# A change to a kernel

A Trainium2 kernel in raw Bass. Each change is traced through the code before it is run; then its result is given, and at the end why.

## The inputs

From the reference program:

~~~python
D_MODEL = 1024
BATCH = 1
SEQ = 512
DEPTH = 1
N_HEADS = 8
HEAD_DIM = 64
N_KV_GROUPS = 2
HEADS_PER_GROUP = N_HEADS // N_KV_GROUPS
ATTN_WIDTH = N_HEADS * HEAD_DIM
KV_WIDTH = N_KV_GROUPS * HEAD_DIM
CMP_BLOCK = 32
CMP_STRIDE = 16
CMP_HIDDEN = 128
SEL_BLOCK = 64
SEL_TOP = 16
WINDOW = 512
Q_CHUNK = 64
FORCE_BONUS = 1.0e4
NEG_INF = -1.0e30
CONV_CH = 512
CONV_WIDTH = 31
FFN_DIM = 2816
FFN_CONV_WIDTH = 3
NORM_EPS = 1e-6
IN_SIZES = (ATTN_WIDTH, KV_WIDTH, KV_WIDTH, KV_WIDTH, KV_WIDTH, KV_WIDTH, KV_WIDTH,
            3 * N_HEADS, 2 * CONV_CH, 2 * D_MODEL)
N_IN = sum(IN_SIZES)
MIX_WIDTH = D_MODEL
ATTN_HEAD_DIM = 64
ATTN_WIDTH_2 = MIX_WIDTH // 2
ATTN_HEADS = ATTN_WIDTH_2 // ATTN_HEAD_DIM
ATTN_KV_HEADS = ATTN_HEADS // 4
ATTN_KV_WIDTH = ATTN_KV_HEADS * ATTN_HEAD_DIM
WINDOW_2 = 128
ATTN_BLOCK = 128
HGRN_KEY_DIM = 128
HGRN_WIDTH = MIX_WIDTH - ATTN_WIDTH_2
HGRN_HEADS = HGRN_WIDTH // HGRN_KEY_DIM
HGRN_VAL_DIM = HGRN_WIDTH // HGRN_HEADS
N_MOD = 6
def setup_inputs(seed=0):
    out = dict(first_inputs(seed))
    for name, value in second_inputs(seed + 1).items():
        if name != "x":
            out[name + "_2"] = value
    return out
def setup_inputs(seed=0):
    import zlib
    import numpy as np
    out = dict(_drawn_inputs(seed))
    spreads = {}
    factors = {'cmp_pe_k': 8.0,
     'cmp_pe_v': 2.763,
     'conv_dw_b': 3.592,
     'conv_ln_g': 2.725,
     'conv_ln_b': 7.485,
     'ffn_dw_b': 3.975,
     'mix_norm_g_2': 4.079,
     'b_in_2': 3.925,
     'attn_sinks_2': 64.0,
     'attn_out_g_2': 23.265,
     'hgrn_lb_logits_2': 8.0,
     'hgrn_out_g_2': 7.863,
     'ffn_norm_g_2': 3.659,
     'conv_b_2': 26.377}
    for name, (base, spread) in spreads.items():
        noise = np.random.default_rng([zlib.crc32(name.encode()), seed]).standard_normal(out[name].shape)
        drawn = base * np.exp(spread * noise) if base else spread * noise
        out[name] = __import__('jax').numpy.asarray(drawn.astype(out[name].dtype))
    for name, factor in factors.items():
        out[name] = (out[name] * factor).astype(out[name].dtype)
    return out
~~~

## The kernel

This version passes the check below. Parts that the changes do not touch are left out, as marked.

~~~python
import itertools
import numpy as np
import concourse.bass as bass
from concourse import mybir
from contextlib import ExitStack
F32 = mybir.dt.float32
F32R = mybir.dt.float32r
U8 = mybir.dt.uint8
ALU = mybir.AluOpType
ACT = mybir.ActivationFunctionType
AX = mybir.AxisListType
P = 128
D = 1024
T = 512
KD = D // P
QT = T // P
HEADS = 8
DH = 64
PAIRS = HEADS // 2
CMP_BLOCK, CMP_STRIDE = 32, 16
NCMP = (T - CMP_BLOCK) // CMP_STRIDE + 1
# ... lines 22 to 30 left out
SCALE = DH ** -0.5
# ... lines 32 to 34 left out
S_U, S_CMP, S_K, S_V, S_Q, S_MERGE = 0, 8, 10, 12, 14, 18
# ... lines 36 to 41 left out
GELU_C = 0.7978845608028654
# ... lines 43 to 76 left out
    bank, freed = {}, {}
# ... lines 78 to 80 left out
        freed[s] = (who, count[who])
# ... lines 82 to 120 left out
def build(nc, a, out):
    where, n_small = small_rows()
    BANK, FREED = evacuations()
    NSM = (n_small + P - 1) // P
    ctx = ExitStack()
    with ctx:
# ... lines 127 to 160 left out
        stat = sb("stat", [P, 64])
# ... lines 162 to 168 left out
        qT = sb("qT", [P, PAIRS, T])
        kT = sb("kT", [P, 2, T])
# ... lines 171 to 181 left out
        cbias = sb("cbias", [P, QT * HEADS, 32])
        cp = sb("cp", [P, QT * HEADS, 32])
        w2 = sb("w2", [P, 2, DH])
        hc = sb("hc", [P, 3, 2, 2, 32])
        kcT = sb("kcT", [P, 32])
# ... lines 187 to 242 left out
        ps = [nc.alloc_psum_tensor(f"ps{i}", [P, 512], F32) for i in range(8)]
        raw_in = [sem(f"raw_in{i}") for i in range(2)]
        hi_done, lo_done, tile_done = sem("hi_done"), sem("lo_done"), sem("tile_done")
        freed = {"act": sem("freed_by_act"), "dve": sem("freed_by_dve")}
# ... lines 247 to 260 left out
        hid_done, hid_copied, gelu_parts, gelu_done = (
            sem("hid_done"), sem("hid_copied"), sem("gelu_parts"), sem("gelu_done"))
        cmp_kv_done, cmp_kv_copied = sem("cmp_kv_done"), sem("cmp_kv_copied")
        wg_split_hi, wg_split, gate_done, gate_ready = sem("wg_split_hi"), sem("wg_split"), sem("gate_done"), sem("gate_ready")
        sig_ready, cbias_ready = sem("sig_ready"), sem("cbias_ready")
        cqk_done, cx_ready, cexp_done, cp_ready = sem("cqk_done"), sem("cx_ready"), sem("cexp_done"), sem("cp_ready")
        hbias_ready, qk_done, scores_ready, exp_done, p_ready = (
            sem("hbias_ready"), sem("qk_done"), sem("scores_ready"), sem("exp_done"), sem("p_ready"))
        pc_turned, ps_turned, pw_turned = sem("pc_turned"), sem("ps_turned"), sem("pw_turned")
        pc_copied, ps_copied, pw_copied = sem("pc_copied"), sem("ps_copied"), sem("pw_copied")
        pv_done, o_copied = sem("pv_done"), sem("o_copied")
# ... lines 272 to 301 left out
        act_chain, dve_chain, pool_chain = sem("act_chain"), sem("dve_chain"), sem("pool_chain")
# ... lines 303 to 381 left out
        def x_ready(eng, norm, k):
            s = {2: S_DOWN + k // 2 * 6 + 4 + k % 2, 5: S_DOWN2 + k // 2 * 6 + 4 + k % 2}[norm]
            eng.wait_ge(freed["dve"], FREED[s][1])
# ... lines 385 to 394 left out
        SUM_COLS = [slice(64 + 4 * half, 68 + 4 * half) for half in range(2)]
        ROOT_COLS = [slice(40 + 8 * half, 44 + 8 * half) for half in range(2)]
        INVERSE_COLS = [slice(44 + 8 * half, 48 + 8 * half) for half in range(2)]
        SUMS_ADDED = 2 * SQUARES2 - 1
        def square2_of(q):
            k = q if q < KD else q - 2
            cols = slice(0, T) if q < 6 else COLS[q // KD]
            return k, cols, rstd[:, :] if q == 0 else hn[:, q % 2, cols]
        def square_of(q):
            k = q if q < KD else q - 4
            cols = slice(0, T) if q < 4 else COLS[q // KD]
# ... lines 406 to 408 left out
        def normed_tile(norm, k):
            return hn[:, k % 2, :] if norm == 3 else (hn, sq)[k // 2 % 2][:, k % 2, :]
        def lo_ready(eng, norm, k):
            eng.wait_ge(n_lo[k % 2], (LO_BASE[norm] + k) // 2 + 1)
        SUMS1, INVERSE1 = slice(40, 40 + QT), slice(44, 44 + QT)
# ... lines 414 to 420 stand in the diff
            flat = rows[:, :, :]
            def put(name, rows_ap, c0=0, c1=P, n=None):
                at, n = where[name][0], n or where[name][1]
                done = 0
                while done < n:
# ... lines 426 to 479 left out
        def hgrn_pool(pool, lo):
# ... lines 481 to 496 left out
            def gated_head(hd):
                pool.wait_ge(r_sq, hd + 1)
                pool.wait_ge(freed["act"], FREED[S_GH + hd][1])
# ... lines 500 to 533 left out
        def _(sp):
# ... lines 535 to 551 left out
            sp.dma_start(sinks[:, 0, :], a["attn_sinks_2"].to_broadcast([P, HEADS])).then_inc(misc_loaded, 16)
# ... lines 553 to 609 left out
        def _(pool):
            chain = [0]
            def link(ins):
                chain[0] += 1
                ins.then_inc(pool_chain, 1)
                pool.wait_ge(pool_chain, chain[0])
# ... lines 616 to 637 left out
            def lo(s, slot=None, count=None):
# ... lines 639 to 642 left out
                pool.tensor_tensor(w_lo[slot % 4][:, 0:nk, :], part[:, :, slot % 2 * P:(slot % 2 + 1) * P],
                                   w_hi[slot % 4][:, 0:nk, :].bitcast(F32), ALU.subtract).then_inc(lo_done, 1)
            def norm_lo(norm, ks=range(1, KD, 2)):
                for k in ks:
                    pool.wait_ge(n_hi, HN_BASE[norm] + k + 1)
                    pool.tensor_tensor(h_lo[:, k, :], normed_tile(norm, k), h_hi[:, k, :].bitcast(F32),
                                       ALU.subtract).then_inc(n_lo[1], 1)
# ... lines 650 to 673 left out
        def _(act):
            chain = [0]
            def link(ins):
                chain[0] += 1
                ins.then_inc(act_chain, 1)
                act.wait_ge(act_chain, chain[0])
            def hi(s):
                if s >= S_END:
                    return
                u = s // 2
                act.wait_ge(raw_in[u % 2], RAW_COUNT[u])
                if s >= 4:
                    act.wait_ge(tile_done, s - 3)
                nk = DEPTH_OF[s]
                part = raw[u % 2][:, 0:nk * 256].rearrange("p (k n) -> p k n", k=nk)
                act.activation(w_hi[s % 4][:, 0:nk, :], part[:, :, s % 2 * P:(s % 2 + 1) * P],
                               ACT.Copy).then_inc(hi_done, 1)
            def evac(s, dst, func=ACT.Copy, src=None, **kw):
                act.wait_ge(tile_done, s + 1)
                act.activation(dst, ps[BANK[s]][:, :] if src is None else src, func, **kw).then_inc(freed["act"], 1)
# ... lines 694 to 702 left out
            def root(norm):
                act.wait_ge(summed, SUM_BASE[norm] + KD)
                act.activation(rstd[:, :], ps[7][:, :], ACT.Sqrt, scale=1.0 / D, bias=eps_t[:, 0:1]).then_inc(rooted, 1)
            def half_square(b, q):
# ... lines 707 to 709 left out
                else:
                    act.wait_ge(freed["dve"], FREED[SPLIT_FROM[b] + k][1])
# ... lines 712 to 767 left out
            act.activation(stat[:, SUMS1], stat[:, SUMS1], ACT.Sqrt, scale=1.0 / D, bias=eps_t[:, 0:1]).then_inc(rooted, 1)
# ... lines 769 to 781 left out
            act.activation(nq_bias[:, :], col("bq", 0, PAIRS), ACT.Copy, scale=-SCALE).then_inc(cond_ready, 1)
# ... lines 783 to 785 left out
            for h in range(HEADS):
                g, i = divmod(h, PAIRS)
                dst = cbias[:, g * 16:(g + 1) * 16, :].rearrange("p (t i) n -> p t i n", i=PAIRS)[:, :, i, :]
                act.activation(dst, cdist[:, :, :], ACT.Copy, scale=SLOPES[h]).then_inc(cbias_ready, 1)
# ... lines 790 to 793 left out
            for s in range(S_U, S_CMP):
                if s:
                    hi(s + 4)
                if s % 4 >= 2:
                    j = s // 4 * 2 + s % 2
                    if j >= 2:
                        act.wait_ge(freed["dve"], FREED[s - 6][1])
                    act.wait_ge(tile_done, s + 1)
                    act.activation(sgt[j % 2], ps[BANK[s]][:, :], ACT.Sigmoid).then_inc(freed["act"], 1)
            for s in range(S_CMP, S_K):
                hi(s + 4)
            for s in range(S_K, S_Q):
                hi(s + 4)
                evac(s, kT[:, s - S_K, :] if s < S_V else sq[:, s - S_V, :])
            act.wait_ge(gate_done, 1)
            act.wait_ge(freed["dve"], FREED[S_U + 4][1])
            act.activation(hn[0:24, 0, :], ps[5][0:24, :], ACT.Sigmoid).then_inc(gate_ready, 1)
            for n in range(2):
# ... lines 812 to 823 stand in the diff
            def head_bias(i):
                if i >= 2:
                    act.wait_ge(scores_ready, 4 * QT * (i - 1))
                elif i:
                    act.wait_ge(sig_turned, 1)
                    act.wait_ge(hid_turned, 1)
                for g in range(2):
                    act.activation(hbias[i % 2][g], dist[:, :], ACT.Copy, scale=SLOPES[i + 4 * g]).then_inc(hbias_ready, 1)
            def exponentials(j):
                for g in range(2):
                    act.wait_ge(scores_ready, 2 * j + g + 1)
# ... lines 835 to 844 stand in the diff
                if j < NI:
                    i, t, b = ITEMS1[j]
                    if (t, b) == (0, 0) and i + 1 < PAIRS:
                        head_bias(i + 1)
                    if j:
                        exponentials(j)
# ... lines 851 to 861 stand in the diff
                        act.wait_ge(pv_done, m - 1)
                    act.wait_ge(ps_turned, m + 1)
                    act.activation(pT[:, m % 2, 0, 0:L], ps[6][:, 0:L], ACT.Copy).then_inc(ps_copied, 1)
                if j < NI and j % 2 == 0:
                    hi(S_MERGE + j // 2 + 4)
                    if j >= 2:
                        s = S_MERGE + j // 2 - 1
                        evac(s, mg[:, s - S_MERGE, :], ACT.Tanh, scale=0.5)
# ... lines 870 to 873 left out
                if j == NI + 1:
                    evac(S_ATTN - 1, mg[:, 2 * KD - 1, :], ACT.Tanh, scale=0.5)
                    act.wait_ge(pw_turned, NI)
                    attention_hi(2)
                if j >= 2 and (j - 1) % (2 * QT) == 0:
                    i = (j - 1) // (2 * QT) - 1
                    act.wait_ge(pv_done, 2 * QT * (i + 1))
                    act.activation(qT[:, i, :], ps[2][:, :], ACT.Copy).then_inc(o_copied, 1)
# ... lines 882 to 890 left out
            act.activation(rstd[:, :], ps[5][:, :], ACT.Sqrt, scale=1.0 / CONV_CH, bias=eps_t[:, 0:1]).then_inc(ln_root, 1)
# ... lines 892 to 900 left out
            for s in range(S_CONV, S_OUT):
# ... lines 902 to 904 left out
                act.activation(h_hi[:, m, :], ps[BANK[s]][:, :], ACT.Copy, scale=0.5).then_inc(m_hi, 1)
            split_norm_act(0, S_UP)
            def ffn_act(s0, second):
# ... lines 908 to 910 left out
                with act.Fori(0, FT // 2) as i:
                    act.activation(scratch[:, :], eps_t[:, :], ACT.Silu)
                    for j in range(4):
# ... lines 914 to 921 left out
                        if half == 0 or not second:
# ... lines 923 to 925 left out
                            act.activation((ua, uv)[half][:, t, :], ps[BANK[s0 + j]][:, :], ACT.Identity,
                                           scale=col(wname, m + 2 * wide), bias=col(bname, m)).then_inc(biased, 1)
# ... lines 928 to 1017 left out
            for u in range(NS + 2):
                r = u % 2
                if u < NS:
                    L = P if STEPS[u][1] == 0 else 2 * P
                    act.wait_ge(s2_ready, u + 1)
                    for g in range(2):
                        act.activation(sc2[:, r, g, 0:L], sc2[:, r, g, 0:L], ACT.Exp, scale=-1.0,
                                       bias=stat[:, 18 + 12 * r + g:19 + 12 * r + g],
                                       accum_out=stat[:, 20 + 12 * r + g:21 + 12 * r + g]).then_inc(e2_done, 1)
# ... lines 1027 to 1042 left out
                if 1 <= u <= NS:
                    m = u - 1
                    t = STEPS[m][1]
                    L = P if t == 0 else 2 * P
# ... lines 1047 to 1075 left out
            def head_part_hi(hd):
                act.wait_ge(r_norm, hd + 1)
                act.activation(mixed_hi[:, PAIRS + hd, :], ps[HEAD_BANK[hd]][:, :], ACT.Copy).then_inc(r_hi, 1)
# ... lines 1079 to 1091 left out
            act.activation(stat[:, 0:QT], ps[7][:, 0:QT], ACT.Sqrt, scale=1.0 / D, bias=eps_t[:, 0:1]).then_inc(y_root, 1)
            act.wait_ge(y_inv, 1)
            act.wait_ge(y_turned, 1)
            for t in range(QT):
                act.activation(y_out[:, t, 0:512], ps[Y_BANK[0][t]][:, :], ACT.Copy,
                               scale=stat[:, QT + t:QT + t + 1]).then_inc(y_copied[0], 1)
        @block.vector
        def _(dve):
            chain = [0]
            def link(ins):
                chain[0] += 1
                ins.then_inc(dve_chain, 1)
                dve.wait_ge(dve_chain, chain[0])
            def half_add(b, q):
# ... lines 1106 to 1109 left out
                dve.tensor_tensor(rstd[:, cols], src, rstd[:, cols], ALU.add).then_inc(half_added, 1)
# ... lines 1111 to 1130 left out
            def split_norm(b, residual, gain, shift=None, between=lambda k: None):
                s0 = SPLIT_FROM[b]
                def whole(k):
                    dve.wait_ge(tile_done, s0 + k + 1)
                    residual(k, slice(0, T)).then_inc(freed["dve"], 1)
# ... lines 1136 to 1177 left out
            for k in range(4):
                dve.wait_ge(x_turned, k + 1)
                dve.tensor_copy(xT[:, k, :], ps[k][:, :]).then_inc(x_copied[0], 1)
                if k == 1:
                    dve.wait_ge(rooted, ROOT[0])
                    dve.reciprocal(stat[:, INVERSE1], stat[:, SUMS1]).then_inc(inverted, 1)
            dve.wait_ge(first_turned, 2)
            link(dve.tensor_copy(rstd[:, :], ps[7][:, :]))
            for k in range(KD + 2):
# ... lines 1187 to 1192 left out
                if k >= 2 and k % 2 == 0:
                    m = k - 2
                    dve.wait_ge(n_hi, HN_BASE[0] + m + 1)
                    dve.tensor_tensor(h_lo[:, m, :], normed_tile(0, m), h_hi[:, m, :].bitcast(F32),
                                      ALU.subtract).then_inc(n_lo[0], 1)
# ... lines 1198 to 1205 left out
            dve.tensor_tensor(lower[:, 1, :], l1, lower[:, 2, :], ALU.subtract).then_inc(lb_max, 1)
# ... lines 1207 to 1212 left out
            dve.tensor_scalar(lower[:, 3, :], lower[:, 2, :], -1.0, 1.0, ALU.mult, ALU.add).then_inc(lb_ready, 1)
            dve.wait_ge(wg_split_hi, 1)
            dve.tensor_tensor(wg_lo[:, :, :], wg[:, :, :], wg_hi[:, :, :].bitcast(F32), ALU.subtract).then_inc(wg_split, 1)
            def glu(n):
                s = S_U + n // 2 * 4 + n % 2
                dve.wait_ge(freed["act"], FREED[s + 2][1])
                dve.tensor_tensor(z[:, n, PAD:PAD + T], ps[BANK[s]][:, :], sgt[n % 2], ALU.mult).then_inc(freed["dve"], 1)
            def taps(pair, m0, m1):
                for m in range(m0, m1):
                    for c in (2 * pair, 2 * pair + 1):
                        src = z[:, c, m:m + T]
                        w = col("conv_dw_w", 4 * m + c)
                        was = ps[2 + c % 2][:, :] if m < IN_PSUM[pair] else acc[:, c, :]
                        out = ps[2 + c % 2][:, :] if m + 1 < IN_PSUM[pair] else acc[:, c, :]
                        if m == 0:
                            dve.wait_ge(tap_done, 2 * pair * CONV_W)
                            ins = dve.tensor_scalar(out, src, w, col("conv_dw_b", c), ALU.mult, ALU.add)
                        else:
                            dve.wait_ge(tap_done, 2 * pair * CONV_W + 2 * m + c % 2 - 1)
                            ins = dve.scalar_tensor_tensor(out=out, in0=src, scalar=w, in1=was, op0=ALU.mult, op1=ALU.add)
                        ins.then_inc(tap_done, 1)
            def row_minimum(j):
                i, t, b = ITEMS1[j]
                L = (t + 1) * P
                for g in range(2):
                    if (t, b) == (0, 0):
                        dve.wait_ge(hbias_ready, 2 * i + g + 1)
                    dve.wait_ge(qk_done, 2 * j + g + 1)
# ... lines 1241 to 1243 left out
                    dve.tensor_tensor_reduce(out=sc[:, j % 2, g, 0:L], in0=ps[4 + g][:, 0:L],
                                             in1=hbias[i % 2][g][:, (QT - 1 - t) * P:T], scale=1.0, scalar=3.0e38,
                                             op0=ALU.add, op1=ALU.min, accum_out=stat[:, q:q + 1])\
                       .then_inc(scores_ready, 1)
# ... lines 1248 to 1250 left out
            dve.wait_ge(freed["dve"], FREED[S_U + 1][1])
# ... lines 1252 to 1255 left out
            for n in range(2):
# ... lines 1257 to 1259 left out
                for half in range(2):
                    b = blk[:, n, half * 16:(half + 1) * 16, :]
                    tok = src[:, half * 16:half * 16 + NCMP * CMP_STRIDE].rearrange("p (m i) -> p i m", i=CMP_STRIDE)
                    ins = dve.tensor_tensor(b, tok, pe_v[:, half * 16:(half + 1) * 16].unsqueeze(2)
                                            .to_broadcast([P, 16, NCMP]), ALU.add)
                ins.then_inc(freed["dve"], 1)
            dve.wait_ge(freed["dve"], FREED[S_U + 5][1])
            taps(1, 0, 16)
            dve.wait_ge(hid_done, 1)
            for g in range(2):
                dve.tensor_copy(hn[0:NCMP, 1, g * 256:(g + 1) * 256], ps[6 + g][0:NCMP, 0:256]).then_inc(hid_rows, 1)
            dve.wait_ge(sig_turned, 1)
            dve.tensor_copy(gates[:, :, :].rearrange("p t n -> p (t n)"), ps[5][:, 0:QT * 24]).then_inc(sig_ready, 1)
            taps(1, 16, 18)
            dve.wait_ge(hid_turned, 1)
            H = lambda n: hc[:, n, :, :, :].rearrange("p n g m -> p (n g) m")[:, :, 0:NCMP]
            hid = ps[6][:, 0:128].rearrange("p (a m) -> p a m", m=32)[:, :, 0:NCMP]
            link(dve.tensor_copy(H(0), hid))
            link(dve.scalar_tensor_tensor(out=H(1), in0=hid, scalar=0.044715, in1=H(0), op0=ALU.mult, op1=ALU.mult))
            dve.scalar_tensor_tensor(out=H(1), in0=H(1), scalar=1.0, in1=hid, op0=ALU.add, op1=ALU.mult).then_inc(gelu_parts, 1)
            dve.wait_ge(gelu_done, 1)
            dve.scalar_tensor_tensor(out=H(2), in0=H(1), scalar=1.0, in1=hid, op0=ALU.add, op1=ALU.mult).then_inc(hid_copied, 1)
            taps(1, 18, 20)
# ... lines 1283 to 1299 stand in the diff
                dve.wait_ge(cexp_done, g + 1)
                link(dve.tensor_reduce(low, x, AX.X, ALU.add))
                link(dve.reciprocal(low, low))
                dve.wait_ge(sig_ready, 1)
                gc = gates[:, :, 12 * g:12 * g + 12].rearrange("p t (i c) -> p t i c", c=3)[:, :, :, 0]
                by_tile = low.rearrange("p (t i) -> p t i", t=QT)
                link(dve.tensor_tensor(by_tile, by_tile, gc, ALU.mult))
                link(dve.tensor_tensor(x, x, low.unsqueeze(2).to_broadcast([P, 16, NCMP]), ALU.mult))
                for t in range(QT):
                    xt = cp[:, g * 16 + t * 4:g * 16 + t * 4 + 4, 0:NCMP]
                    v = cvalid[:, t, 0:NCMP].unsqueeze(1).to_broadcast([P, 4, NCMP])
                    ins = dve.tensor_tensor(xt, xt, v, ALU.mult)
                ins.then_inc(cp_ready, 1)
            def scaled_weights(j):
                i, t, b = ITEMS1[j]
                q = 2 * (j % 2)
                dve.wait_ge(exp_done, 2 * j + 2)
                link(dve.reciprocal(stat[:, 8 + q:10 + q], stat[:, 4 + q:6 + q]))
# ... lines 1318 to 1320 left out
                for g in range(2):
                    x = sc[:, j % 2, g, 0:(t + 1) * P]
                    ins = dve.tensor_scalar(x, x, stat[:, 8 + q + g:9 + q + g], None, ALU.mult)
                ins.then_inc(p_ready, 1)
            scaled_weights(0)
            for j in range(1, NI + 1):
                if j < NI:
                    row_minimum(j)
                if 2 <= j and IN_PSUM[1] + j - 2 < CONV_W:
                    taps(1, IN_PSUM[1] + j - 2, IN_PSUM[1] + j - 1)
                if 10 <= j < 13:
                    dve.wait_ge(tap_done, CC * CONV_W)
                    if j > 10:
                        dve.wait_ge(acc_added, j - 10)
                    dve.tensor_tensor(rstd[:, :], acc[:, 0, :] if j == 10 else rstd[:, :], acc[:, j - 9, :],
                                      ALU.add).then_inc(acc_added, 1)
                m = j - 1
                L2 = (ITEMS1[m][1] + 1) * P
                dve.wait_ge(pw_turned, m + 1)
# ... lines 1340 to 1351 stand in the diff
                dve.tensor_tensor(att_lo[:, i, :], qT[:, i, :], att_hi[:, i, :].bitcast(F32),
                                  ALU.subtract).then_inc(att_lo_done, 1)
            def centre(c):
                dve.scalar_tensor_tensor(out=acc[:, c, :], in0=ps[4][:, :], scalar=-1.0 / CONV_CH, in1=acc[:, c, :],
                                         op0=ALU.mult, op1=ALU.add).then_inc(ln_centred, 1)
# ... lines 1357 to 1365 left out
            def gated(s, out, m):
                dve.wait_ge(freed["act"], FREED[S_MERGE + m][1])
# ... lines 1368 to 1380 left out
            for c in range(CC):
                dve.wait_ge(cv_hi_done, c + 1)
                dve.tensor_tensor(cv_lo[:, c, :], acc[:, c, :], cv_hi[:, c, :].bitcast(F32),
                                  ALU.subtract).then_inc(cv_lo_done, 1)
                gated_attention(4 + c)
            def merged_lo(m):
                dve.wait_ge(m_hi, m + 1)
                dve.scalar_tensor_tensor(out=h_lo[:, m, :], in0=ps[BANK[S_CONV + m]][:, :], scalar=0.5,
                                         in1=h_hi[:, m, :].bitcast(F32), op0=ALU.mult,
                                         op1=ALU.subtract).then_inc(freed["dve"], 1)
            dve.wait_ge(freed["dve"], FREED[S_CONV - 1][1])
            for m in range(KD + 1):
                if m < KD:
# ... lines 1394 to 1396 left out
                    dve.tensor_tensor(t, t, mg[:, m, :], ALU.add).then_inc(merged, 1)
                if m:
                    merged_lo(m - 1)
            def ada_reduce(n, loaded, i=None):
# ... lines 1401 to 1403 left out
                dve.tensor_tensor(ada[buf][:, :, :], ada[buf][:, :, :],
                                  cond[:, :].unsqueeze(2).to_broadcast([P, KD, P]), ALU.mult).then_inc(ada_scaled, 1)
# ... lines 1406 to 1408 left out
                dve.tensor_reduce(ada_sum[buf][:, :], ada[buf][:, :, :].rearrange("p k n -> p n k"), AX.X,
                                  ALU.add).then_inc(ada_summed, 1)
# ... lines 1411 to 1415 left out
            def ffn_dve(s0, second):
# ... lines 1417 to 1420 left out
                with dve.Fori(0, FT // 2) as i:
                    for j in range(4):
# ... lines 1423 to 1433 left out
                        dve.scalar_tensor_tensor(out=u[:, t, 1:T], in0=src[:, 0:T - 1], scalar=col(wname, m + wide),
                                                 in1=u[:, t, 1:T], op0=ALU.mult, op1=ALU.add).then_inc(tap1_done, 1)
                        dve.wait_ge(tap1_done, n)
                        dve.scalar_tensor_tensor(out=u[:, t, 2:T], in0=src[:, 0:T - 2], scalar=col(wname, m),
                                                 in1=u[:, t, 2:T], op0=ALU.mult, op1=ALU.add).then_inc(freed["dve"], 1)
                        if j == 1 and not second:
                            ada_reduce(ADA_EARLY, i * 16 + 16 * (ADA_EARLY // 2 + 1), i)
                    for t in range(2):
                        if second:
                            dve.wait_ge(freed["dve"], i * 4 + (FREED[s0][1] + 2 + t))
                            dve.sem_inc(prod_done, 1)
                        else:
                            dve.wait_ge(silu_done, i * 2 + (t + 1))
                            dve.wait_ge(freed["dve"], i * 4 + (FREED[s0][1] + 2 + t))
                            dve.tensor_tensor(uv[:, t, :], uv[:, t, :], ua[:, t, :], ALU.mult).then_inc(prod_done, 1)
                    for t in range(2):
                        k = i * 2 + t
                        dve.wait_ge(g_hi_done, i * 2 + (second * FT + t + 1))
                        dve.tensor_tensor(g_lo[:, bass.ds(k, 1), :].rearrange("p a n -> p (a n)"), uv[:, t, :],
                                          g_hi[:, bass.ds(k, 1), :].rearrange("p a n -> p (a n)").bitcast(F32),
                                          ALU.subtract).then_inc(g_lo_done, 1)
# ... lines 1455 to 1463 left out
            def add_square2(q):
# ... lines 1465 to 1471 left out
                dve.tensor_tensor(rstd[:, cols], src, rstd[:, cols], ALU.add).then_inc(sums_added, 1)
                dve.scalar_tensor_tensor(out=sq[:, 0, cols], in0=src, scalar=g, in1=sq[:, 0, cols],
                                         op0=ALU.mult, op1=ALU.add).then_inc(sums_added, 1)
            next_ada = itertools.count(ADA_EARLY + ADA_UP)
            for n in range(20):
                if n % 6 >= 4:
                    dve.wait_ge(tile_done, S_DOWN + n + 1)
                    residual2(n, slice(0, T)).then_inc(freed["dve"], 1)
# ... lines 1480 to 1497 left out
            def inverses2(half):
# ... lines 1499 to 1504 left out
                dve.scalar_tensor_tensor(out=stat[:, at + 2:at + 4], in0=with_gain, scalar=1.0 / D, in1=spare,
                                         op0=ALU.mult, op1=ALU.add).then_inc(mean_ready, 1)
                dve.wait_ge(rooted, HALF_ROOT[1] + half + 1)
                dve.reciprocal(stat[:, INVERSE_COLS[half]], stat[:, ROOT_COLS[half]]).then_inc(inverted, 1)
# ... lines 1509 to 1538 left out
            for h in range(HG):
                dve.wait_ge(freed["act"], FREED[S_FH + h][1])
                dve.tensor_scalar(hf[:, h, :], hf[:, h, :], lower[:, 3, h:h + 1], lower[:, 2, h:h + 1],
                                  ALU.mult, ALU.add).then_inc(f_ready, 1)
                dve.wait_ge(f_ready, 2 * h + 1)
                dve.tensor_scalar(hk[:, h, :], hf[:, h, :], -1.0, 1.0, ALU.mult, ALU.add).then_inc(f_ready, 1)
# ... lines 1545 to 1620 left out
            for u in range(NS):
                i, t = STEPS[u]
                L = P if t == 0 else 2 * P
                r = u % 2
                at = 16 + 12 * r
                low, least, total, sink, inv = (stat[:, at + 2 * n:at + 2 * n + 2] for n in range(5))
# ... lines 1627 to 1630 left out
                for g in range(2):
                    ins = dve.tensor_tensor_reduce(out=sc2[:, r, g, 0:L], in0=ps[4 + g][:, 0:L], in1=dist2[:, 2 * P - L:],
                                                   scale=1.0, scalar=3.0e38, op0=ALU.add, op1=ALU.min,
# ... lines 1634 to 1636 left out
                dve.tensor_tensor(sink, least, of_pair(0), ALU.add).then_inc(s2_ready, 1)
# ... lines 1638 to 1655 left out
            for i in range(PAIRS + 1):
# ... lines 1657 to 1659 left out
                if i:
                    dve.wait_ge(n2_hi, i)
                    dve.tensor_tensor(mixed_lo[:, i - 1, :], q2T[:, i - 1, :], mixed_hi[:, i - 1, :].bitcast(F32),
                                      ALU.subtract).then_inc(n2_lo, 1)
            for hd in range(HG + 1):
# ... lines 1665 to 1670 left out
                if hd:
                    dve.wait_ge(r_hi, hd)
                    dve.tensor_tensor(mixed_lo[:, PAIRS + hd - 1, :], ps[HEAD_BANK[hd - 1]][:, :],
                                      mixed_hi[:, PAIRS + hd - 1, :].bitcast(F32), ALU.subtract).then_inc(r_lo, 1)
# ... lines 1675 to 1678 left out
            def gated_residual(s, k, gate):
                dve.wait_ge(tile_done, s + 1)
                gated(s, k, gate, slice(0, T)).then_inc(freed["dve"], 1)
# ... lines 1682 to 1685 left out
            for k in range(KD):
                gated_residual(S_DOWN2 + k // 2 * 6 + 4 + k % 2, k, 5)
                dve.wait_ge(squared, SQ_BASE[5] + k + 1)
                if k:
                    if k >= 2:
                        dve.wait_ge(squares_added, k - 1)
                    dve.tensor_tensor(hn[:, 0, :], sq[:, 0, :] if k == 1 else hn[:, 0, :], sq[:, k % 2, :],
                                      ALU.add).then_inc(squares_added, 1)
                dve.wait_ge(freed["dve"], FREED[S_DOWN2 + k // 2 * 6 + 4 + k % 2][1])
                dve.tensor_scalar(xT[:, k, :], xT[:, k, :], col("final_norm_g_2", k), None, ALU.mult).then_inc(y_ready, 1)
            dve.wait_ge(y_root, 1)
            dve.reciprocal(stat[:, QT:2 * QT], stat[:, 0:QT]).then_inc(y_inv, 1)
# ... lines 1698 to 1703 left out
        def _(pe):
# ... lines 1705 to 1806 left out
            pe.wait_ge(freed["dve"], FREED[S_CMP + 1][1])
# ... lines 1808 to 1811 left out
            for n in range(2):
                pe.wait_ge(freed["act"], FREED[S_V + n][1])
# ... lines 1814 to 1817 left out
            for n in range(2):
                for m in range(CMP_BLOCK):
                    for g in range(2):
                        ins = pe.matmul(ps[6 + g][0:NCMP, n * P:(n + 1) * P], blk[g * DH:(g + 1) * DH, n, m, :],
                                        w1[n][g * DH:(g + 1) * DH, m, :], start=m == 0, stop=m == CMP_BLOCK - 1)
            ins.then_inc(hid_done, 1)
            pe.wait_ge(gate_ready, 1)
            for t in range(QT):
# ... lines 1826 to 1831 stand in the diff
                    pe.wait_ge(hid_rows, 2)
                    for m in range(4):
                        g, n = divmod(m, 2)
                        ins = pe.transpose(ps[6][:, n * 64 + g * 32:n * 64 + g * 32 + NCMP], hn[0:NCMP, 1, m * P:(m + 1) * P],
                                           ident[0:NCMP, 0:NCMP])
                    ins.then_inc(hid_turned, 1)
                if s == S_Q + 1:
                    pe.wait_ge(hid_copied, 1)
                    pe.wait_ge(misc_loaded, 48)
                    for g in range(2):
                        pe.matmul(ps[7][g * DH:(g + 1) * DH, 0:NCMP], w2[:, 0, :], hc[:, 2, 0, g, 0:NCMP],
                                  start=True, stop=True)
                    for g in range(2):
# ... lines 1845 to 1872 stand in the diff
                    tile(S_MERGE + j // 2, h_hi, h_lo, part=(4 * (j % 2), 4 * (j % 2) + 4))
                if j == NI:
                    pe.wait_ge(scores_ready, 2 * NI)
                    pe.wait_ge(acc_added, CC - 1)
                    pe.matmul(ps[4][:, :], ones[:, :], rstd[:, :], start=True, stop=True).then_inc(ln_sum, 1)
                if j <= NI:
                    m = j - 1
# ... lines 1880 to 1890 stand in the diff
                    for g in range(2):
                        if m:
                            pe.wait_ge((ps_copied, pw_copied)[g], m)
                        for kt in range(t + 1):
                            ins = pe.transpose(ps[6 + g][:, kt * P:(kt + 1) * P], sc[:, m % 2, g, kt * P:(kt + 1) * P],
                                               ident[:, :])
                        ins.then_inc((ps_turned, pw_turned)[g], 1)
                if j >= 2:
                    m = j - 2
                    i, t, b = ITEMS1[m]
                    pe.wait_ge(ps_copied, m + 1)
                    pe.wait_ge(pw_copied, m + 1)
                    if m and m % (2 * QT) == 0:
# ... lines 1904 to 1910 stand in the diff
                        for g in range(2):
                            ins = pe.matmul(o[g], vN[:, b, kt, g * DH:(g + 1) * DH], pT[:, m % 2, g, kt * P:(kt + 1) * P],
                                            start=b == 0 and kt == 0, stop=b == 1 and kt == t)
                    ins.then_inc(pv_done, 1)
            for s in range(S_ATTN, S_CONV):
                tile(s, att_hi, att_lo, ready=parts(att_lo_done) if s == S_ATTN else None)
                if s == S_ATTN + 1:
                    for c in range(CC):
                        pe.wait_ge(ln_sq, c + 1)
                        ins = pe.matmul(ps[5][:, :], ones[:, :], (sq, hn)[c // 2][:, c % 2, :], start=c == 0, stop=c == CC - 1)
                    ins.then_inc(ln_sqsum, CC)
# ... lines 1922 to 1931 left out
            into_split_norm(0, h_hi, h_lo, parts(freed["dve"], FREED[S_CONV][1] - 1), early_ada)
            def ffn_pe(s0, b):
# ... lines 1934 to 1942 left out
                with pe.Fori(0, FT // 2 - 1) as i:
                    for j in range(4):
                        s = s0 + 4 + j
                        pe.wait_ge(lo_done, i * 4 + (s + 1))
                        pe.wait_ge(freed["dve"], i * 4 + (FREED[s][1] - 4))
# ... lines 1948 to 2020 left out
            def turn_values(n):
                pe.wait_ge(freed["act"], FREED[VALUE_TILES[n]][1])
# ... lines 2023 to 2090 left out
            for u in range(NS + 2):
                if u < NS:
                    i, t = STEPS[u]
                    L = P if t == 0 else 2 * P
                    if t == 0:
                        pe.wait_ge(freed["act"], FREED[Q2_TILES[i]][1])
                    if u:
                        pe.wait_ge(s2_ready, u)
                    for g in range(2):
                        grp = slice(g * DH, (g + 1) * DH)
# ... lines 2101 to 2103 left out
                    if s - 2 in VALUE_TILES and u % 2 == 0:
                        pe.wait_ge(values_copied, VALUE_TILES.index(s - 2) + 1)
# ... lines 2106 to 2189 left out
~~~

## The check

Each version is built for the chip and then run in the instruction-level simulator with its race detector on. The run must end, and the outputs must be finite and agree with the reference within bounds. A version can fail by a data race, a semaphore race, a deadlock, NaN or inf, wrong values, a read of memory that it has not written, or a refusal by the build. The simulator fills memory that was never written with NaN and refuses most reads of bytes that still belong to an earlier tile.

## Change 1, to the kernel above

~~~diff
--- before.py
+++ after.py
@@ -414,7 +414,9 @@
         MIXED_ROOTS = stat[:, 40:40 + MIXED + QT]
         NI = 2 * PAIRS * QT
         IN_PSUM = [CONV_W, 26]
-        ITEMS1 = [(i, t, b) for i in range(PAIRS) for t in range(QT) for b in range(2)]
+        ITEMS1 = [(0, t, b) for b in range(2) for t in range(QT)]
+        ITEMS1 += [(i, t, b) for i in range(1, PAIRS) for t in range(QT) for b in range(2)]
+        WITH_COMPRESSED = [m for m, (i, t, b) in enumerate(ITEMS1) if b]
         STEPS = [(i, t) for i in range(PAIRS) for t in range(QT)]
         NS = len(STEPS)
         def small_dmas(eng, which):
@@ -812,12 +814,6 @@
                 act.wait_ge(v_turned, n + 1)
                 act.activation(vN[:, n, :, :].rearrange("p t n -> p (t n)"), ps[BANK[S_V + n]][:, :],
                                ACT.Copy).then_inc(v_copied, 1)
-            for s in range(S_Q, S_MERGE):
-                hi(s + 4)
-                if s == S_Q + 1:
-                    act.wait_ge(gelu_parts, 1)
-                    act.activation(hc[:, 1, :, :, 0:NCMP], hc[:, 1, :, :, 0:NCMP], ACT.Tanh, scale=GELU_C).then_inc(gelu_done, 1)
-                evac(s, qT[:, s - S_Q, :], scale=-SCALE)
             squares = hbias[0] + hbias[1]
             def attention_hi(i):
                 act.activation(att_hi[:, i, :], qT[:, i, :], ACT.Copy).then_inc(att_hi_done, 1)
@@ -835,10 +831,17 @@
                     x = sc[:, j % 2, g, 0:(ITEMS1[j][1] + 1) * P]
                     act.activation(x, x, ACT.Exp, scale=-1.0, bias=stat[:, 2 * (j % 2) + g:2 * (j % 2) + g + 1],
                                    accum_out=stat[:, 4 + 2 * (j % 2) + g:5 + 2 * (j % 2) + g]).then_inc(exp_done, 1)
-            head_bias(0)
+            for s in range(S_Q, S_MERGE):
+                if s == S_Q + 1:
+                    act.wait_ge(gelu_parts, 1)
+                    act.activation(hc[:, 1, :, :, 0:NCMP], hc[:, 1, :, :, 0:NCMP], ACT.Tanh, scale=GELU_C).then_inc(gelu_done, 1)
+                if s == S_Q + 2:
+                    head_bias(0)
+                hi(s + 4)
+                evac(s, qT[:, s - S_Q, :], scale=-SCALE)
             exponentials(0)
             for c in range(2):
-                act.wait_ge(cx_ready, c + 1)
+                act.wait_ge(cx_ready, c + 3)
                 x = cp[:, c * 16:(c + 1) * 16, 0:NCMP]
                 act.activation(x, x, ACT.Exp, scale=-1.0).then_inc(cexp_done, 1)
             for j in range(NI + 2):
@@ -851,11 +854,11 @@
                 if 1 <= j <= NI:
                     m = j - 1
                     L = (ITEMS1[m][1] + 1) * P
-                    n = m // 2
-                    if m % 2:
+                    if ITEMS1[m][2]:
+                        n = WITH_COMPRESSED.index(m)
                         act.wait_ge(pc_turned, n + 1)
                         if n:
-                            act.wait_ge(pv_done, 2 * n)
+                            act.wait_ge(pv_done, WITH_COMPRESSED[n - 1] + 1)
                         act.activation(pcT[0:NCMP, :, :], ps[3][0:NCMP, 0:2 * P].rearrange("p (g n) -> p g n", g=2),
                                        ACT.Copy).then_inc(pc_copied, 1)
                     if m >= 2:
@@ -1283,17 +1286,24 @@
             dve.wait_ge(cmp_kv_done, 1)
             dve.tensor_scalar(kcT[:, 0:NCMP], ps[7][:, 0:NCMP], 0.5, None, ALU.mult)
             dve.tensor_scalar(vcN[0:NCMP, :], ps[7][0:NCMP, 64:64 + P], 0.5, None, ALU.mult).then_inc(cmp_kv_copied, 1)
-            taps(1, 20, IN_PSUM[1])
+            def compressed_scores(pairs):
+                half = slice(2 * pairs, 2 * pairs + 2)
+                by_head = lambda v: v.rearrange("p (t i) m -> p t i m", i=PAIRS)[:, :, half, 0:NCMP]
+                for g in range(2):
+                    x = by_head(cp[:, g * 16:(g + 1) * 16, :])
+                    dve.wait_ge(cqk_done, 2 * pairs + g + 1)
+                    link(dve.tensor_tensor(x, by_head(ps[6 + g][:, :].rearrange("p (n m) -> p n m", m=32)),
+                                           by_head(cbias[:, g * 16:(g + 1) * 16, :]), ALU.add))
+                    low = stat[:, 32 + 16 * g:48 + 16 * g].rearrange("p (t i) -> p t i", i=PAIRS)[:, :, half]
+                    link(dve.tensor_reduce(low, x, AX.X, ALU.min))
+                    dve.tensor_tensor(x, x, low.unsqueeze(3).to_broadcast([P, QT, 2, NCMP]),
+                                      ALU.subtract).then_inc(cx_ready, 1)
+            taps(1, 20, 24)
+            dve.wait_ge(cbias_ready, HEADS)
+            compressed_scores(0)
+            taps(1, 24, IN_PSUM[1])
             row_minimum(0)
-            for g in range(2):
-                x = cp[:, g * 16:(g + 1) * 16, 0:NCMP]
-                dve.wait_ge(cqk_done, g + 1)
-                dve.wait_ge(cbias_ready, HEADS)
-                link(dve.tensor_tensor(x, ps[6 + g][:, :].rearrange("p (n m) -> p n m", m=32)[:, :, 0:NCMP],
-                                       cbias[:, g * 16:(g + 1) * 16, 0:NCMP], ALU.add))
-                low = stat[:, 32 + 16 * g:48 + 16 * g]
-                link(dve.tensor_reduce(low, x, AX.X, ALU.min))
-                dve.tensor_tensor(x, x, low.unsqueeze(2).to_broadcast([P, 16, NCMP]), ALU.subtract).then_inc(cx_ready, 1)
+            compressed_scores(1)
             def compressed_weights(g):
                 x = cp[:, g * 16:(g + 1) * 16, 0:NCMP]
                 low = stat[:, 32 + 16 * g:48 + 16 * g]
@@ -1340,12 +1350,10 @@
                 if m >= 2:
                     dve.wait_ge(pv_done, m - 1)
                 dve.tensor_copy(pT[:, m % 2, 1, 0:L2], ps[7][:, 0:L2]).then_inc(pw_copied, 1)
-                if j == 1:
-                    compressed_weights(0)
                 if j < NI:
                     scaled_weights(j)
-                if j == 1:
-                    compressed_weights(1)
+                if 2 <= j < 4:
+                    compressed_weights(j - 2)
             def attention_lo(i):
                 dve.wait_ge(att_hi_done, i + 1)
                 dve.wait_ge(pv_done, NI - 1 + i // 2)
@@ -1826,6 +1834,24 @@
                 ins = pe.transpose(ps[5][:, t * 24:(t + 1) * 24], hn[0:24, 0, t * P:(t + 1) * P], ident[0:24, 0:24])
             ins.then_inc(sig_turned, 1)
             pe.wait_ge(v_copied, 2)
+            def scores(j):
+                i, t, b = ITEMS1[j]
+                L = (t + 1) * P
+                for g in range(2):
+                    grp = slice(g * DH, (g + 1) * DH)
+                    if j:
+                        pe.wait_ge(scores_ready, 2 * j + g - 1)
+                    pe.matmul(ps[4 + g][:, 0:L], qT[grp, i, t * P:(t + 1) * P], kT[grp, b, 0:L],
+                              start=True, stop=True).then_inc(qk_done, 1)
+            def compressed_scores(i):
+                pe.wait_ge(freed["act"], FREED[S_Q + i][1])
+                for t in range(QT):
+                    n = (t * PAIRS + i) * 32
+                    for g in range(2):
+                        ins = pe.matmul(ps[6 + g][:, n:n + NCMP], qT[g * DH:(g + 1) * DH, i, t * P:(t + 1) * P],
+                                        kcT[g * DH:(g + 1) * DH, 0:NCMP], start=True, stop=True)
+                        if t == QT - 1 and i % 2:
+                            ins.then_inc(cqk_done, 1)
             for s in range(S_Q, S_MERGE):
                 tile(s, h_hi, h_lo)
                 if s == S_Q:
@@ -1845,28 +1871,15 @@
                         ins = pe.matmul(ps[7][0:NCMP, 64 + g * DH:64 + (g + 1) * DH], hc[:, 2, 1, g, 0:NCMP],
                                         w2[:, 1, :], start=True, stop=True)
                     ins.then_inc(cmp_kv_done, 1)
+                if s == S_Q + 2:
+                    pe.wait_ge(cmp_kv_copied, 1)
+                    compressed_scores(0)
+                    compressed_scores(1)
+            pe.wait_ge(sig_ready, 1)
+            scores(0)
+            compressed_scores(2)
+            compressed_scores(3)
             tile(S_MERGE, h_hi, h_lo, part=(0, 4))
-            pe.wait_ge(sig_ready, 1)
-            pe.wait_ge(freed["act"], FREED[S_MERGE - 1][1])
-            def scores(j):
-                i, t, b = ITEMS1[j]
-                L = (t + 1) * P
-                for g in range(2):
-                    grp = slice(g * DH, (g + 1) * DH)
-                    if j:
-                        pe.wait_ge(scores_ready, 2 * j + g - 1)
-                    pe.matmul(ps[4 + g][:, 0:L], qT[grp, i, t * P:(t + 1) * P], kT[grp, b, 0:L],
-                              start=True, stop=True).then_inc(qk_done, 1)
-            scores(0)
-            pe.wait_ge(cmp_kv_copied, 1)
-            for t in range(QT):
-                for i in range(PAIRS):
-                    n = (t * PAIRS + i) * 32
-                    for g in range(2):
-                        ins = pe.matmul(ps[6 + g][:, n:n + NCMP], qT[g * DH:(g + 1) * DH, i, t * P:(t + 1) * P],
-                                        kcT[g * DH:(g + 1) * DH, 0:NCMP], start=True, stop=True)
-                        if (t, i) == (QT - 1, PAIRS - 1):
-                            ins.then_inc(cqk_done, 1)
             for j in range(1, NI + 2):
                 if j < NI:
                     scores(j)
@@ -1880,11 +1893,11 @@
                     i, t, b = ITEMS1[m]
                     pe.wait_ge(p_ready, m + 1)
                     if j == 1:
-                        pe.wait_ge(cx_ready, 2)
+                        pe.wait_ge(cx_ready, 4)
                     if b:
                         pe.wait_ge(cp_ready, 2)
-                        if m > 1:
-                            pe.wait_ge(pc_copied, m // 2)
+                        if m > WITH_COMPRESSED[0]:
+                            pe.wait_ge(pc_copied, WITH_COMPRESSED.index(m))
                         for g in range(2):
                             ins = pe.transpose(ps[3][0:NCMP, g * P:(g + 1) * P], cp[:, g * 16 + t * 4 + i, 0:NCMP], ident[:, :])
                         ins.then_inc(pc_turned, 1)
@@ -1904,7 +1917,7 @@
                         pe.wait_ge(o_copied, m // (2 * QT))
                     o = [ps[2][g * DH:(g + 1) * DH, t * P:(t + 1) * P] for g in range(2)]
                     if b:
-                        pe.wait_ge(pc_copied, m // 2 + 1)
+                        pe.wait_ge(pc_copied, WITH_COMPRESSED.index(m) + 1)
                         for g in range(2):
                             pe.matmul(o[g], vcN[:, g * DH:(g + 1) * DH], pcT[:, g, :], start=False, stop=False)
                     for kt in range(t + 1):
~~~

### Trace

1. The diff, hunk by hunk.
 - ITEMS1: pair 0 now runs b=0 for t=0..3, then b=1 for t=0..3. Pairs 1..3 keep their order. WITH_COMPRESSED is new.
 - Act: the S_Q evacuation loop moves below the helpers, `head_bias(0)` runs inside it at S_Q+2, and the gelu Tanh precedes `hi`. The cx_ready wait becomes c+3.
 - Act: the pcT copy is indexed by WITH_COMPRESSED (ps[3], pc_turned, pv_done, pc_copied).
 - DVE: compressed scores run in two halves (ps[6], ps[7], cp, stat 32..63, cqk_done, cx_ready).
 - DVE: `compressed_weights` moves to j=2 and j=3.
 - PE: compressed scores go per pair inside and after the S_Q loop. The FREED[S_MERGE-1] wait goes, and tile S_MERGE moves later.
 - PE: the cx_ready, pc_copied and PV waits are renumbered.

2. Item lists. NI = 2*4*4 = 32. ITEMS1 has 8 + 24 = 32 entries. Items 0..3 are (0,0..3,0) and items 4..7 are (0,0..3,1). Item 8 is (1,0,0), item 9 is (1,0,1), and item 31 is (3,3,1). WITH_COMPRESSED = [4,5,6,7,9,11,...,31], 16 entries. `(t, b) == (0, 0)` still holds only at items 0, 8, 16 and 24, so the hbias waits 2i+g+1 and `head_bias(i + 1)` keep their meaning.

3. cqk_done and cx_ready. PE increments cqk_done for i=1 (1, 2) and i=3 (3, 4). DVE waits 2*pairs+g+1 = 1, 2, then 3, 4. cx_ready reaches 1, 2 for half 0 and 3, 4 for half 1. Act waits 3 for c=0, when both halves of group 0 are written, and 4 for c=1. PE waits 4 before the transposes reuse ps[6] and ps[7]. The counts match.

4. DVE operands of `compressed_scores`. x is [P, 4, 2, 31] with steps 128, 32, 1: three free dimensions, which fits the three 3-D patterns the Trainium skill (DVE: scalar operands, raw-bit mode, write accounting and state across instructions) gives for tensor_tensor. Only one input is in PSUM. low is [P, 4, 2], the shape of a reduction over m, and its broadcast has a zero last step. stat 32..47 and 48..63 fit stat's 64 columns. `link` orders add before reduce and reduce before subtract.

5. Could the pcT handshake deadlock? First trip, m=4: n=0, Act waits pc_turned 1, and PE's `m > 4` is false. Next, m=5 at j=6: PE runs scores(6), waits pc_copied 1 (Act's copy at j=5), turns ps[3], then turns sc after ps_copied 5 and pw_copied 5, both from j=5. It then issues PV of m=4 with pc_copied 1, which gives pv_done 5. Act waits pc_turned 2 and pv_done WITH_COMPRESSED[0]+1 = 5. Neither side needs the other's later step. Middle, m=9: n=4, Act waits pv_done 8 and PE waits pc_copied 4. Last, m=31: n=15, Act waits pv_done 30, reached by PV of m=29 at PE j=31, while Act is at j=32. No cycle.

6. `compressed_weights` now comes at j=2 and j=3. The first reader of cp is the transpose for m=4 at PE j=5, behind `pe.wait_ge(cp_ready, 2)`. Act's Exp of cp comes before its j loop and depends on DVE's two halves, which precede `scaled_weights(0)`. DVE waits cexp_done before it rewrites cp. This closes.

7. The removed FREED[S_MERGE-1] wait. `compressed_scores(i)` waits FREED[S_Q+i] for each pair, all before the j loop, so qT is covered: `scores(0)` reads pair 0 after the wait for S_Q. Whether ps[4] or ps[5] holds a Q tile depends on BANK, which is left out. The gate columns in ps[5] are covered by sig_ready.

8. Act's gelu wait before hi(S_Q+5): gelu_parts needs hid_turned, issued after tile(S_Q), whose weights were converted at hi(S_K+2) or earlier. No cycle. head_bias(0) has no wait of its own; the storage behind hbias[0] is left out.

9. Can PE write ps[6+g] while DVE reads it? DVE half 0 reads columns of i=0,1 after cqk_done 1 and 2. PE then runs tile(S_Q+3), scores(0) and `compressed_scores(2)`, which writes i=2 columns of the same banks. Its printed wait is on freed["act"], and Act's evacuations of the Q tiles do not wait for cx_ready. No printed line orders the two. The bytes are disjoint: for t=0, i=0,1 cover columns 0..62 and i=2 starts at 64. The bank is shared, and the Trainium skill (PSUM) says overlapping accesses in one bank and quadrant collide. After cmp_kv_done, DVE has four tap rounds before half 0, and PE has two 512-column projection tiles before its write, so actual overlap depends on timing. This is a possible B.

10. The PV accumulation in ps[2] under the new order. The destination is `o = [ps[2][g * DH:(g + 1) * DH, t * P:(t + 1) * P] ...]`, with `start=b == 0 and kt == 0` and `stop=b == 1 and kt == t`. For pair 0:
 - m=0: start on columns 0..127, partitions 0..63 and 64..127.
 - m=1: start on columns 128..255 of the same bank and quadrants.
 - m=2: start on columns 256..383.
 - m=3: start on columns 384..511; kt=1..3 add.
 Four groups are now open together. Previously b=1 followed b=0 for each t, so one group closed before the next started.

11. What do those starts clear? The Trainium skill (PSUM) states that a first_mm matmul clears the written-bits of the whole 2 KiB bank in the quadrants it writes, keeps the data, and that a later matmul without the flag overwrites where the bit is clear. After m=3 only columns 384..511 have set bits. At m=4 (t=0, b=1) the first matmul is `pe.matmul(o[g], vcN..., start=False, stop=False)`. Columns 0..127 have clear bits, so it replaces the b=0 partial sum. The kt matmul then adds to that replacement. m=5 and m=6 do the same for columns 128..255 and 256..383. m=7 adds correctly.

12. Does a later line restore the lost sums? Act copies ps[2] to qT[:, 0, :] at j=9 after pv_done 8, and att_hi/att_lo are taken from it. The b=0 attention output for t=0..2 of pair 0, heads 0 and 4, is simply absent. Values stay finite. Pairs 1..3 have adjacent (b=0, b=1) items and accumulate properly: m=8 starts columns 0..127, m=9 adds before m=10 starts.

13. Weighing. On a chip the overwrite in step 11 occurs on every schedule, because PE issues these matmuls in program order. It removes one whole attention branch from 384 of 512 tokens in two heads. The bank sharing in step 9 touches disjoint columns and collides only if the times overlap; it remains the second possibility. Counts and handshakes closed. The forecast is finite output that disagrees with the reference.

Verdict before the run: it gives wrong values (chance of passing: 4 in 100).

### Result

The version failed with a data race.

~~~text
PsumBankConflict: PSUM bank conflict (core 0): PE WRITE(ps6) and the earlier DVE READ(ps6) both use PSUM bank 6, partitions 0-31, and nothing orders them: the earlier instruction is DVE instruction #158 and engine PE is only synchronized with DVE instructions through #149.
Prior Instruction I-2885 : DVE TensorTensor wait:S[cqk_done]>=1 out=[dt.float32@cp_95_set:[[1024, 128], [128, 4], [32, 2], [1, 31]]] in=[dt.float32@ps6_set:[[512, 128], [128, 4], [32, 2], [1, 31]], dt.float32@cbias_94_set:[[1024, 128], [128, 4], [32, 2], [1, 31]]] op=AluOpType.add  update:S[dve_chain]++1
Current Instruction I-5567 :  PE Matmult wait:S[freed_by_act]>=11 out=[dt.float32@ps6_set+64:[[512, 128], [1, 31]]] in=[dt.float32@kcT_98_set:[[32, 64], [1, 31]], dt.float32@qT_82_set+1024:[[2048, 64], [1, 128]]] start_tensor_calc=True stop_tensor_calc=True tile_size=(64, 128) tile_position=(0, 0) 
~~~

## Trying a fix

Step 9 found this: compressed_scores(2) waits freed_by_act>=11, then PE writes ps6+64, unordered after DVE #158, the half-0 add; PE knows only #149. It needs cx_ready 2, covering both banks. Steps 10 and 11 also hold: only each pair's first PV matmul may start ps[2].

~~~diff
--- before.py
+++ after.py
@@ -1878,4 +1878,5 @@
             pe.wait_ge(sig_ready, 1)
             scores(0)
+            pe.wait_ge(cx_ready, 2)
             compressed_scores(2)
             compressed_scores(3)
@@ -1924,5 +1925,5 @@
                         for g in range(2):
                             ins = pe.matmul(o[g], vN[:, b, kt, g * DH:(g + 1) * DH], pT[:, m % 2, g, kt * P:(kt + 1) * P],
-                                            start=b == 0 and kt == 0, stop=b == 1 and kt == t)
+                                            start=t == 0 and b == 0 and kt == 0, stop=b == 1 and kt == t)
                     ins.then_inc(pv_done, 1)
             for s in range(S_ATTN, S_CONV):
~~~

DVE reaches cx_ready 2 from work PE issued earlier, so the wait closes no cycle. In each pair, t=0 clears the written-bits; later columns then overwrite once and accumulate, so all b=0 sums survive. The remaining risk is a left-out bank or alias exposed by the earlier head_bias(0) or the removed FREED wait, or a check that wants a start per group. A pass is more likely than not. Chance of passing: 76 in 100.

The patched version stopped with an error in the simulator.

~~~text
RuntimeError: I-5818: start=False matmul into ps2 outside an open accumulation group in that PSUM bank (none started, already stopped, or the data belongs to another group): missing start=True?
~~~

### A second try, on top of the first

The first race is gone: its wait held. The second edit fell short, because it merged each pair's accumulation in ps2 into one group but kept the old stop. That group opens at m=0, where t and b are 0. At m=4, item (0,0,1), `stop=b == 1 and kt == t` closes it. m=5, item (0,1,1), then issues its vcN matmul with start=False, which is "already stopped" in the words of the message. The message names I-5818 but no item; m=5 is likely, as the first item after a stop. In pairs 1..3 the same slip follows m=9, 17 and 25, since t=1 no longer starts. The stop has to fall on the pair's last matmul, at t == QT - 1, b == 1 and kt == t. A new start would clear the other columns' bits.

~~~diff
--- before.py
+++ after.py
@@ -1925,5 +1925,6 @@
                         for g in range(2):
                             ins = pe.matmul(o[g], vN[:, b, kt, g * DH:(g + 1) * DH], pT[:, m % 2, g, kt * P:(kt + 1) * P],
-                                            start=t == 0 and b == 0 and kt == 0, stop=b == 1 and kt == t)
+                                            start=t == 0 and b == 0 and kt == 0,
+                                            stop=t == QT - 1 and b == 1 and kt == t)
                     ins.then_inc(pv_done, 1)
             for s in range(S_ATTN, S_CONV):
~~~

Each pair now has one start and one stop per g, and Act reads ps[2] only after the pair's last pv_done. No semaphore count changes. The written-bits let columns of t=1..3 overwrite on first touch and add at b=1. If the simulator instead refused those first touches, the error would return. Later code was never reached in this order, so a hidden bank or alias conflict remains possible, though the printed counts close. Chance of passing: 77 in 100.

The patched version passed the check.

The pass confirms that both reported faults are gone; it was not run on a chip. The wait on `cx_ready` and the PV flags together cure them, and no hunk was run alone. The wait holds PE before pairs 2 and 3 until both of DVE's half-0 subtracts are done, a little longer than the two reads of the banks need. The first try's "only each pair's first PV matmul" is not exact: `for g in range(2)` makes two starts per pair. That I-5818 is m=5 stays likely. The code shows no other place to mend.

## Why change 1 failed

The PSUM page of the Trainium skill says that two engines in one bank and quadrant collide even at disjoint columns, so the next PE write needs an order after DVE's read. Before the change, PE wrote all four pairs before `cqk_done`, and its transposes reused the banks only after `pe.wait_ge(cx_ready, 2)`. In the repair the same wait is enough, because `link` makes each group's add finish before the subtract that increments `cx_ready`. A chip would be harmed whenever the two accesses overlap in time; how often is not run.

The PV groups share a bank too. By the same page, one start clears the bits of the whole bank in the quadrants it writes, so t=0..3 can share one group per g: each column range is first overwritten and then added to. The simulator also refuses a start=False matmul of these PV groups after a stop when no new start has opened a group. The page says that the last-matmul flag has no observable effect on hardware, so the early stop by itself would not change a chip's sums. Before the change, each t's group closed before the next start, and the early clearing did no harm.

The trace in hindsight. Step 9 found this pair, quoted the right columns, and concluded "No printed line orders the two", but then wrote "actual overlap depends on timing". Step 13 repeated this as "collides only if the times overlap" and ranked it below the value fault. The assumption was that a race must overlap to be reported. The check runs a race detector, which reports the missing order, and the unordered PE write comes before the j loop and before any output is compared. The printed code shows both: `compressed_scores(2)` precedes the first PV matmul. The counts of step 3 are right, but they do not order PE's next write after DVE's read. Step 8 names the wrong call: the weights of tile(S_Q) are converted by `hi(s + 4)` at s = S_K, which is hi(S_K+4), not hi(S_K+2). That call still comes before the gelu wait, so its finding of no cycle stands.

Steps 10 and 11 hold by the PSUM page. The failing run stopped earlier, so the wrong values are not run. The first try moved the start but left the stop for each t, and the simulator refused a matmul outside an open group. The patched version has neither slip: each pair's start and stop per g stand at its first and last PV matmul.

To carry over. When one batch of PSUM writes is split so that another engine reads the first part early, look for an order, direct or through other engines, from that read to the next write in the same bank and quadrant, even at disjoint columns. If nothing orders them, a race detector's verdict comes ahead of a value fault later in the program. When accumulation groups in one bank are merged, move the stop together with the start.
